# A change to a kernel

A Trainium2 kernel in raw Bass. Each change is traced through the code before it is run; then its result is given, and at the end why.

## The inputs

From the reference program:

~~~python
D_MODEL = 1024
BATCH = 1
SEQ = 256
DEPTH = 2
DEC_BATCH = 1
DEC_SEQ = 1024
PAST_LEN = 256
GRID_W = 64
N_HEADS = 16
HEAD_DIM = D_MODEL // N_HEADS
WIN_H = 8
WIN_W = 16
Q_BW = WIN_W
KEY_BW = 2 * WIN_W
CTX_QBLOCK = 128
D_FF = ((8 * D_MODEL // 3 + 255) // 256) * 256
N_BANDS = 16
PE_DIM = 1 + 2 * N_BANDS
FILT_W = 64
MOD_SHIFT = 0.05
DECAY_MIN = math.log(1e2) / 1.5
DECAY_MAX = math.log(1e2) / 0.3
N_HY = (DEPTH + 1) // 2
N_NA = DEPTH // 2
ALPHA = (2 * DEPTH) ** 0.25
BETA = (8 * DEPTH) ** -0.25
LN_EPS = 1e-5
kernel_name = "hyena_natten_deepnorm_dit_step"
_drawn_inputs = setup_inputs
def setup_inputs(seed: int = 0) -> dict:
    key = jax.random.key(seed)
    ks = iter(jax.random.split(key, 40))
    f32 = jnp.float32
    def nrm(shape, scale):
        return jax.random.normal(next(ks), shape, f32) * scale
    D = D_MODEL
    return {
        "x_prompt": nrm((BATCH, SEQ, D), 1.0),
        "x_sample": nrm((DEC_BATCH, DEC_SEQ, D), 1.0),
        "cache_k": nrm((DEC_BATCH, N_NA, N_HEADS, PAST_LEN, HEAD_DIM), 1.0),
        "cache_v": nrm((DEC_BATCH, N_NA, N_HEADS, PAST_LEN, HEAD_DIM), 1.0),
        "c": nrm((DEC_BATCH, D), 1.0),
        "c_ctx": nrm((D,), 1.0),
        "ada_w": nrm((DEPTH, D, 6 * D), 0.5 * D ** -0.5),
        "ada_b": nrm((DEPTH, 6 * D), 0.02),
        "ln1_g": 1.0 + nrm((DEPTH, D), 0.02),
        "ln1_b": nrm((DEPTH, D), 0.02),
        "ln2_g": 1.0 + nrm((DEPTH, D), 0.02),
        "ln2_b": nrm((DEPTH, D), 0.02),
        "ffn_w_in": nrm((DEPTH, D, 2 * D_FF), D ** -0.5),
        "ffn_w_out": nrm((DEPTH, D_FF, D), BETA * D_FF ** -0.5),
        "hy_w_in": nrm((N_HY, D, 3 * D), D ** -0.5),
        "hy_sconv_w": nrm((N_HY, 3, 3 * D), 3 ** -0.5),
        "hy_sconv_b": nrm((N_HY, 3 * D), 0.02),
        "hy_pe_w1": nrm((N_HY, PE_DIM, FILT_W), PE_DIM ** -0.5),
        "hy_pe_b1": nrm((N_HY, FILT_W), 0.02),
        "hy_pe_w2": nrm((N_HY, FILT_W, FILT_W), FILT_W ** -0.5),
        "hy_pe_b2": nrm((N_HY, FILT_W), 0.02),
        "hy_pe_w3": nrm((N_HY, FILT_W, 2 * D), FILT_W ** -0.5),
        "hy_sin_freq": 1.0 + nrm((N_HY, 2, FILT_W), 0.1),
        "hy_decay": jax.random.uniform(next(ks), (N_HY, 2 * D), f32, DECAY_MIN, DECAY_MAX),
        "hy_bias": nrm((N_HY, D), 1.0),
        "hy_w_out": nrm((N_HY, D, D), BETA * D ** -0.5),
        "na_w_qkv": nrm((N_NA, D, 3 * D), D ** -0.5),
        "na_rpb": nrm((N_NA, N_HEADS, 2 * WIN_H - 1, 2 * WIN_W - 1), 0.1),
        "na_w_out": nrm((N_NA, D, D), BETA * D ** -0.5),
    }
def setup_inputs(seed=0):
    import zlib
    import numpy as np
    out = dict(_drawn_inputs(seed))
    spreads = {}
    factors = {'cache_k': 8.0, 'cache_v': 7.547, 'na_rpb': 64.0}
    for name, (base, spread) in spreads.items():
        noise = np.random.default_rng([zlib.crc32(name.encode()), seed]).standard_normal(out[name].shape)
        drawn = base * np.exp(spread * noise) if base else spread * noise
        out[name] = __import__('jax').numpy.asarray(drawn.astype(out[name].dtype))
    for name, factor in factors.items():
        out[name] = (out[name] * factor).astype(out[name].dtype)
    return out
~~~

## The kernel

This version passes the check below. Parts that the changes do not touch are left out, as marked.

~~~python
import concourse.bass as bass
from concourse import mybir
from collections import namedtuple
from contextlib import ExitStack
import math
import numpy as np
F32 = mybir.dt.float32
F32R = mybir.dt.float32r
BF16 = mybir.dt.bfloat16
ALU = mybir.AluOpType
ACT = mybir.ActivationFunctionType
AX = mybir.AxisListType
D = 1024
KT = D // 128
LS, LP = 1024, 256
TOK = LS + LP
CHUNKS = ((0, 512), (512, 1024), (1024, TOK))
# ... lines 18 to 35 left out
def hyena_natten_step(nc, t):
    ctx = ExitStack()
    with ctx:
        names = [0]
        def sb(name, shape, dt=F32, where=ctx):
            names[0] += 1
            return where.enter_context(nc.sbuf_tensor(f"{name}_{names[0]}", shape, dt))
        def sem(name, where=ctx):
            names[0] += 1
            if where is ctx:
                return ctx.enter_context(nc.semaphore(f"{name}_{names[0]}"))
            handle = nc.alloc_semaphore(f"{name}_{names[0]}")
            stage_sems.append(handle)
            return handle
# ... lines 50 to 142 left out
        with stage() as st:
# ... lines 144 to 197 left out
            dec_ok, pe_k, win_ok, ker_ok, pq_ok, ph_ok, pl_ok, dft, odd_ok, spec_ev, pe_c, mod_ok = [
                sem(n, st) for n in ("dec_ok", "pe_k", "win_ok", "ker_ok", "pq_ok", "ph_ok", "pl_ok", "dft", "odd_ok",
                                 "spec_ev", "pe_c", "mod_ok")]
            coef, xh_ok, xm_ok, xl_p, xl_v = [sem(n, st) for n in ("coef", "xh_ok", "xm_ok", "xl_p", "xl_v")]
            z_ok, conv, cst, s_ok, fold, tr, th_ok, tl_ok, s_out, x0_out, a_in, cb_in, cb_ok, ad_ok = [
                sem(n, st) for n in ("z_ok", "conv", "cst", "s_ok", "fold", "tr", "th_ok", "tl_ok", "s_out", "x0_out",
                                 "a_in", "cb_in", "cb_ok", "ad_ok")]
            a_in = [a_in, sem("a_in1", st)]
# ... lines 206 to 334 left out
            def _(pool):
                pool.memset(meanw[:, :], 1.0 / D)
                pool.memset(eps[:, :], EPS)
                def basis_lo(j):
                    w = basis_width(j)
                    pool.wait_ge(bs_hi, j + 1)
                    pool.tensor_tensor(basis_part(j, 1)[:, 0:w], basis_raw(j), basis_part(j, 0)[:, 0:w].bitcast(F32),
                                       ALU.subtract).then_inc(bs_ok, 1)
                def pq_low(g):
                    pool.wait_ge(ph_ok, g + 1)
                    pool.tensor_tensor(pq_l[g // 10 % 2][:, g % 10, :, :], pq[:, g % 2, :, :],
                                       pq_h[g // 10 % 2][:, g % 10, :, :].bitcast(F32), ALU.subtract).then_inc(pl_ok, 1)
                def w3_low(q):
                    pool.wait_ge(w3_hi, q + 1)
                    pool.tensor_tensor(w3l[q % 2], w3[:, q % 2, :, :], w3h[q % 2].bitcast(F32), ALU.subtract).then_inc(w3_ok, 1)
                def hidden_low(h):
                    c0, c1 = HALVES[h]
                    pool.wait_ge(hs_hi, h + 1)
                    pool.tensor_tensor(hs[64:128, c0:c1], hd2[64:128, c0:c1], hs[64:128, c0:c1].bitcast(F32),
                                       ALU.subtract).then_inc(hs_ok, 1)
# ... lines 355 to 376 left out
                def x_low(k):
                    pool.wait_ge(xm_ok, k + 1)
                    pool.tensor_tensor(xk(k, 1), xr[k // 4][:, k % 4, 1, :], xk(k, 0).bitcast(F32),
                                       ALU.subtract).then_inc(xl_p, 1)
# ... lines 381 to 388 left out
            def _(act):
                def basis_hi(j):
                    act.wait_ge(bs_in[j], 16)
                    act.activation(basis_part(j, 0)[:, 0:basis_width(j)], basis_raw(j), ACT.Copy).then_inc(bs_hi, 1)
# ... lines 393 to 396 left out
                def w3_high(q):
# ... lines 398 to 400 left out
                    act.activation(w3h[q % 2], w3[:, q % 2, :, :], ACT.Copy).then_inc(w3_hi, 1)
# ... lines 402 to 406 left out
                def pq_high(g):
# ... lines 408 to 412 left out
                    act.activation(pq_h[g // 10 % 2][:, g % 10, :, :], pq[:, g % 2, :, :], ACT.Copy).then_inc(ph_ok, 1)
                def odd_half(s):
# ... lines 415 to 417 left out
                    act.activation(odd[s % 2], bank(s)[:, 256:512], ACT.Copy).then_inc(odd_ok, 1)
# ... lines 419 to 428 left out
                def sine(layer, h):
# ... lines 430 to 433 left out
                    else:
                        act.activation(hd2[:, c0:c1], arg[:, c0:c1], ACT.Sin, scale=-TURN).then_inc(sin_ok, 1)
                        act.wait_ge(sin_ok, 2 * layer + h + 1)
                        act.activation(hs[:, c0:c1], hd2[:, c0:c1], ACT.Copy).then_inc(hs_hi, 1)
# ... lines 438 to 480 left out
                def high(i, cc, r):
                    b0, b1, src = TR[r]
                    act.wait_ge(tr, 1 + i * 6 + (3 * cc + r + 1))
                    act.activation(t_h[:, b0:b1, slice(i * 256 + 128 * cc, i * 256 + 128 * cc + 128)],
                                   src[:, 0:128 * (b1 - b0)].rearrange("p (b c) -> p b c", c=128),
                                   ACT.Copy).then_inc(th_ok, 1)
# ... lines 487 to 514 left out
            def _(dve):
                dve.wait_ge(m_in, 64)
                def phase(layer, h):
# ... lines 518 to 528 left out
                    dve.scalar_tensor_tensor(a, c, MAGIC, a, ALU.subtract, ALU.subtract).then_inc(arg_ok, 1)
# ... lines 530 to 537 left out
                def generate(g):
# ... lines 539 to 550 left out
                    dve.tensor_tensor(pq[:, g % 2, 1, :], fwd, tap_b, ALU.subtract).then_inc(pq_ok, 1)
# ... lines 552 to 573 left out
                def x_low(k):
# ... lines 575 to 580 left out
                    if k % 2:
                        dve.wait_ge(xm_ok, k + 1)
                        dve.tensor_tensor(xk(k, 1), r, xk(k, 0).bitcast(F32), ALU.subtract).then_inc(xl_v, 1)
# ... lines 584 to 606 left out
                def low(i, cc, r):
# ... lines 608 to 610 left out
                    dve.tensor_tensor(t_l[:, b0:b1, cs], src[:, 0:128 * (b1 - b0)].rearrange("p (b c) -> p b c", c=128),
                                      t_h[:, b0:b1, cs].bitcast(F32), ALU.subtract).then_inc(tl_ok, 1)
# ... lines 613 to 780 left out
        with stage() as st:
# ... lines 782 to 800 left out
            z_ok, cst, conv, x0_out = [sem(n, st) for n in ("z_ok", "cst", "conv", "x0_out")]
# ... lines 802 to 805 left out
            c_mm, ch_ok, cl_ok, l67_ok, y67_in, h67_ok = [
                sem(n, st) for n in ("c_mm", "ch_ok", "cl_ok", "l67_ok", "y67_in", "h67_ok")]
            g_in, y_out = [sem("g_in0", st), sem("g_in1", st)], [sem("y_out0", st), sem("y_out1", st)]
            pr_ok, y_ok, p_mm = sem("pr_ok", st), sem("y_ok", st), sem("p_mm", st)
            b_in, bh_ok, bl_ok, sx_in, an_ok, yp_ok, ya, yb2, g_ok, ah_ok, al_ok = [
                sem(n, st) for n in ("b_in", "bh_ok", "bl_ok", "sx_in", "an_ok", "yp_ok", "ya", "yb", "g_ok", "ah_ok", "al_ok")]
            sx_in = [sx_in, sem("sx_in1", st)]
# ... lines 813 to 817 left out
            def high_two(act, j):
                c = e0 + 2 + j
                act.wait_ge(w_loaded[c % 2], 16 * (c // 2) + 16)
                act.activation(x2_h[:, j, :], raw[:, c % 2, :], ACT.Copy).then_inc(w_hi, 1)
            def low_two(eng, j):
# ... lines 823 to 825 left out
                eng.tensor_tensor(x2_l[j], raw[:, c % 2, :], x2_h[:, j, :].bitcast(F32),
                                  ALU.subtract).then_inc(w_split, 1)
# ... lines 828 to 878 left out
            def _(pool):
                def add(f, hf):
# ... lines 881 to 883 left out
                    pool.tensor_tensor(y[1], y[1], pr[:, hf, 1, :], ALU.subtract).then_inc(y_ok, 1)
# ... lines 885 to 900 left out
            def _(act):
                def ctx_high(n):
                    act.wait_ge(y_ok, 18 + 2 * (n // 2))
                    act.activation(yc_h[:, n, :], yc[:, n, :], ACT.Copy).then_inc(ch_ok, 1)
# ... lines 905 to 908 left out
                def inverse_high(f):
                    act.wait_ge(b_in, 16 * f + 16)
                    act.activation(piece(ib_h, f), raw_piece(), ACT.Copy).then_inc(bh_ok, 1)
# ... lines 912 to 929 left out
                for j in range(2):
                    act.wait_ge(y67_in, 32)
                    act.activation(wh[:, (e0 + j) % 2, 768:1024], y67[:, j, :], ACT.Copy).then_inc(h67_ok, 1)
# ... lines 933 to 936 left out
                for c in range(8):
# ... lines 938 to 942 left out
                    act.activation(an[:, :], pi[c % 2][1], ACT.Copy).then_inc(an_ok, 1)
# ... lines 944 to 951 left out
                    act.activation(yt[:, LS:TOK], pc[:, 256 * c:256 * c + 256], ACT.Copy).then_inc(yp_ok, 1)
# ... lines 953 to 955 left out
                    act.activation(a_h[:, c, :], yt[:, :], ACT.Copy).then_inc(ah_ok, 1)
            @block.vector
            def _(dve):
# ... lines 959 to 968 left out
                for f in range(10):
# ... lines 970 to 986 left out
                    if f == 8:
                        for j in range(2):
                            dve.wait_ge(h67_ok, j + 1)
                            dve.tensor_tensor(wl[:, (e0 + j) % 2, 768:1024], y67[:, j, :],
                                              wh[:, (e0 + j) % 2, 768:1024].bitcast(F32), ALU.subtract).then_inc(l67_ok, 1)
                    if f < 9:
                        dve.wait_ge(bh_ok, f + 1)
                        dve.tensor_tensor(piece(ib_l, f), raw_piece(), piece(ib_h, f).bitcast(F32),
                                          ALU.subtract).then_inc(bl_ok, 1)
                low_two(dve, 0)
                for n in range(4):
                    dve.wait_ge(ch_ok, n + 1)
                    dve.tensor_tensor(yc_l[:, n, :], yc[:, n, :], yc_h[:, n, :].bitcast(F32), ALU.subtract).then_inc(cl_ok, 1)
                for c in range(8):
# ... lines 1001 to 1006 left out
                    dve.tensor_tensor(yt[:, 1023:511:-1], pi[c % 2][0], an[:, :], ALU.subtract).then_inc(ya, 1)
# ... lines 1008 to 1016 left out
                    dve.tensor_tensor(a_l[:, c, :], yt[:, :], a_h[:, c, :].bitcast(F32), ALU.subtract).then_inc(al_ok, 1)
# ... lines 1018 to 1091 left out
        ORDER = (2, 0, 1)
# ... lines 1093 to 1112 left out
        def qkv_parts(st, e0, place, pg, px, n2, y_out):
# ... lines 1114 to 1119 left out
            c_in = [sem(f"c_in{j}", st) for j in range(4)]
            z_out = [sem(f"z_out{j}", st) for j in range(2)]
            ch_ok, cl_ok, c_out, zf_ok, zh_ok, zl_ok, v_mm, vh_ok, vl_ok, vf_ok = [
                sem(n, st) for n in ("ch_ok", "cl_ok", "c_out", "zf_ok", "zh_ok", "zl_ok", "v_mm", "vh_ok", "vl_ok", "vf_ok")]
            q_e, k_e, b_e, ms_in, ms_ok = [sem(n, st) for n in ("q_e", "k_e", "b_e", "ms_in", "ms_ok")]
# ... lines 1125 to 1202 left out
            def qkv_pool(pool):
                pool.wait_ge(y_out, 16 * 24)
                pool.wait_ge(n2.bc, 3)
                def cache_lo(n):
                    pool.wait_ge(ch_ok, n + 1)
                    pool.tensor_tensor(vwl[:, n, :], (zf, zc)[n // 2][:, n % 2, 0:1024], vwh[:, n, :].bitcast(F32),
                                       ALU.subtract).then_inc(cl_ok, 1)
# ... lines 1210 to 1218 left out
                for k in range(KT):
                    pool.wait_ge(w_hi, EV + k + 1)
                    pool.tensor_tensor(vwl[:, k, :], raw[:, (EV + k) % 2, :], vwh[:, k, :].bitcast(F32),
                                       ALU.subtract).then_inc(w_split, 1)
                for j in range(2):
                    split_lo(pool, EV + 8 + j)
            def qkv_act(act):
# ... lines 1226 to 1228 left out
                for n in range(4):
                    act.wait_ge(c_in[n], 16)
                    act.activation(vwh[:, n, :], (zf, zc)[n // 2][:, n % 2, 0:1024], ACT.Copy).then_inc(ch_ok, 1)
                def tile(i, j, kind):
# ... lines 1233 to 1242 left out
                    if kind == 0:
                        act.activation(blocked(zh[:, j, 0:LS]), zf[:, j, 0:LS].rearrange("p (r j c) -> p r j c", j=4, c=16),
                                       ACT.Copy)
                        act.activation(zh[:, j, LS:TOK], zf[:, j, LS:TOK], ACT.Copy).then_inc(zh_ok, 1)
                    else:
                        act.activation(zh[:, j, :], zf[:, j, :], ACT.Copy).then_inc(zh_ok, 1)
# ... lines 1249 to 1257 left out
                for k in range(KT):
                    c = EV + k
                    act.wait_ge(w_loaded[c % 2], 16 * (c // 2) + 16)
                    act.activation(vwh[:, k, :], raw[:, c % 2, :], ACT.Copy).then_inc(w_hi, 1)
                tile(3, 0, 1)
                tile(3, 1, 1)
                for n in range(20):
# ... lines 1265 to 1267 left out
                    if n in (12, 14, 16):
                        c = n // 2 - 6
                        act.wait_ge(ms_in, 16 * c + 16)
                        act.activation(att[2].rearrange("p a b -> p (a b)")[:, 768 * c:768 * c + 768], m_raw[:, :],
                                       ACT.Copy).then_inc(ms_ok, 1)
# ... lines 1273 to 1278 left out
                    act.activation(zv[m % 2][:, 4 * h:4 * h + 4, 0, :],
                                   pv[h][:, :].rearrange("p (n d) -> p n d", d=128), ACT.Copy).then_inc(vh_ok, 1)
                    if m < 2:
                        act.activation(zf[:, m, 512 * h:512 * h + 512], pv[h][:, :], ACT.Copy).then_inc(vf_ok, 1)
            def qkv_dve(dve):
                def tile(i, j, kind):
                    n = 8 * kind + j
                    dve.wait_ge(zh_ok, i * 2 + (n + 1))
                    if kind == 0:
                        dve.wait_ge(cl_ok, 3 + j)
                        dve.tensor_tensor(blocked(zl[:, j, 0:LS]), zf[:, j, 0:LS].rearrange("p (r j c) -> p r j c", j=4, c=16),
                                          blocked(zh[:, j, 0:LS].bitcast(F32)), ALU.subtract)
                        dve.tensor_tensor(zl[:, j, LS:TOK], zf[:, j, LS:TOK], zh[:, j, LS:TOK].bitcast(F32),
                                          ALU.subtract).then_inc(zl_ok, 1)
                    else:
                        dve.tensor_tensor(zl[:, j, :], zf[:, j, :], zh[:, j, :].bitcast(F32),
                                          ALU.subtract).then_inc(zl_ok, 1)
# ... lines 1296 to 1299 left out
                for n in range(20):
# ... lines 1301 to 1307 left out
                    dve.tensor_tensor(zv[m % 2][:, 4 * h:4 * h + 4, 1, :], pv[h][:, :].rearrange("p (n d) -> p n d", d=128),
                                      zv[m % 2][:, 4 * h:4 * h + 4, 0, :].bitcast(F32), ALU.subtract).then_inc(vl_ok, 1)
            def qkv_first(pe, j, ci, ks=range(KT)):
# ... lines 1311 to 1316 left out
                for k in ks:
                    pe.wait_ge(n2.lo, 8 * ci + k + 1)
                    products(pe, e0 + j, [(k, a_h[:, k, :], a_l[:, k, :], pg[j])], (CHUNKS[ORDER[ci]],),
                             k == 0, k == KT - 1)
            def qkv_pe(pe):
                for j in range(2):
                    for k in range(KT):
                        pe.wait_ge(n2.lo, 16 + k + 1)
                        last = products(pe, e0 + j, [(k, a_h[:, k, :], a_l[:, k, :], pg[j])], (CHUNKS[ORDER[2]],),
                                        k == 0, k == KT - 1)
                    last.then_inc(w_used, 1)
                with pe.Fori(0, 7) as i:
                    for j in range(2):
                        pe.wait_ge(w_split, i * 2 + (e0 + j + 3))
                        pe.wait_ge(zf_ok, i * 2 + (j + 1))
                        products(pe, e0 + j, [(k, a_h[:, k, :], a_l[:, k, :], pg[j]) for k in range(KT)],
                                 CHUNKS).then_inc(w_used, 1)
# ... lines 1334 to 1349 left out
        def stage_rest(layer, e0):
            ef = e0 + E_OUT
            eq = ef + E_FFN
            last_layer = layer == 1
            with stage() as st:
                order2 = ORDER
# ... lines 1356 to 1359 left out
                xt = place("x_t", 0, [128, KT, TOK])
# ... lines 1361 to 1371 left out
                xm_e = place("xm_end", 51200, [128, 2, 512])
                a_f = nc.alloc_sbuf_tensor_at(f"a_hi_f32_l{layer}", [128, KT, TOK], F32, offset=base_a).ap()
                tail = CHUNKS[order2[2]][0]
                diag_e = a_f[:, 0:4, 768:896]
                cm = place("st_in", 101376, [128, 16])
                cv = place("st_var", 101440, [128, 8])
                cd = place("st_sd", 101472, [128, 8])
                cr = place("st_r", 101504, [128, 8])
                acc_a = place("ada_acc", 101536, [128, 10, 2])
                pg = [st.enter_context(nc.psum_tensor(f"ps_r{layer}{g}", [128, 1536], F32)) for g in range(2)]
                px = st.enter_context(nc.psum_tensor(f"ps_x{layer}", [128, 1024], F32))
                x_in = [sem(f"x_in{k}", st) for k in range(KT)]
                xs_ok, coef1, coef2, xa_ok, y_out = [sem(n, st) for n in ("xs_ok", "coef1", "coef2", "xa_ok", "y_out")]
# ... lines 1385 to 1390 stand in the diff
                units1 = [(m, c) for m in range(6) for c in ORDER] + [(m, c) for c in ORDER for m in (6, 7)]
                units2 = [(m, c) for c in order2 for m in range(8)]
                ends1 = {(m, 1): e0 + m + 1 for m in range(8)}
                ends2 = {(3, order2[2]): eq - 2, (7, order2[2]): eq}
                n1, n2 = [NORM(u, e, *[sem(f"n{v}_{f}", st) for f in NORM._fields[2:]])
                          for v, (u, e) in enumerate(((units1, ends1), (units2, ends2)))]
                if not last_layer:
                    qkv_sp_in, qkv_sp, qkv_pool, qkv_act, qkv_dve, qkv_first, qkv_pe = qkv_parts(st, eq, place, pg, px, n2, y_out)
                block = st.enter_context(nc.Block())
                def chunk(ln, ci):
                    return (ORDER if ln is n1 else order2)[ci]
                def width(ln, ci):
                    c0, c1 = CHUNKS[chunk(ln, ci)]
                    return c1 - c0
# ... lines 1405 to 1423 left out
                def _(sp):
                    src = t["x"] if layer == 0 else x_d
                    def load_x(k):
                        sp.dma_start(xt[:, k, :], src[k, :, :]).then_inc(x_in[k], 16)
# ... lines 1428 to 1448 left out
                    def step_in(i, e, r):
                        for j in range(4):
                            load_entry(sp, e + 2 + j, wsrc(at(e + 2 + j - wsh, r, 12)), r, 12)
                            if layer == 0 and r is None and j == 1:
                                sp.wait_ge(n1.stat, 3)
# ... lines 1454 to 1456 left out
                            elif layer == 0 and r is not None:
# ... lines 1458 to 1468 left out
                    if not last_layer:
# ... lines 1470 to 1472 left out
                    for ci in range(3):
                        c0, c1 = CHUNKS[order2[ci]]
                        for k in range(KT):
                            if last_layer:
                                sp.wait_ge(xa_ok, 8 + 8 * ci + k + 1)
                                sp.dma_start(t["y"][k, :, c0:c1], xt[:, k, c0:c1]).then_inc(y_out, 16)
                            else:
# ... lines 1480 to 1482 left out
                                sp.dma_start(x_d[k, :, c0:c1], xt[:, k, c0:c1]).then_inc(y_out, 16)
                    if not last_layer:
# ... lines 1485 to 1487 left out
                def _(pe):
                    def stat(ln, ci):
                        c0, c1 = CHUNKS[chunk(ln, ci)]
                        tiles = width(ln, ci) // 128
# ... lines 1492 to 1497 left out
                        small = pg[1] if last else px
# ... lines 1499 to 1507 left out
                    def means(ln, ci):
                        c0, c1 = CHUNKS[chunk(ln, ci)]
                        if ci == 2:
                            pe.wait_ge(ln.xn, 8 * ci)
                        pe.matmul(px[:, 0:c1 - c0], meanw[:, :], s1[:, c0:c1], start=True, stop=True).then_inc(ln.stat, 1)
                    def spread(ln, ci):
                        pe.wait_ge(ln.dg, ci + 1)
                        w = width(ln, ci)
                        d = (diag if ln is n1 else diag_e)[:, 0:w // 128, :]
                        pe.matmul(px[:, 512:512 + w].rearrange("p (a b) -> p a b", b=128), meanw[:, :], d,
                                  start=True, stop=True).then_inc(ln.bc, 1)
                    def out_unit(m, ci):
                        n = pos(n1, m, ci)
                        c0, c1 = CHUNKS[ORDER[ci]]
# ... lines 1522 to 1547 left out
                    def step_in(i, e, r):
# ... lines 1549 to 1562 left out
                        for j in range(2 if r is None else 0, 4):
# ... lines 1564 to 1569 left out
                            products(pe, e + j, [(k, a_h[:, k, :], a_l[:, k, :], pg[j % 2]) for k in range(KT)],
                                     CHUNKS).then_inc(w_used, 1)
# ... lines 1572 to 1616 left out
                    for ci in range(3):
                        for m in range(8):
# ... lines 1619 to 1625 left out
                            if ci and m == 2:
                                stat(n2, ci - 1)
                            if ci and m == 4:
                                spread(n2, ci - 1)
                    if last_layer:
                        stat(n2, 2)
                        means(n2, 2)
                        spread(n2, 2)
                    else:
                        qkv_first(pe, 0, 0)
                        stat(n2, 2)
# ... lines 1637 to 1644 left out
                def _(act):
                    def square(ln, m, ci):
                        n = pos(ln, m, ci)
                        c0, c1 = CHUNKS[chunk(ln, ci)]
# ... lines 1649 to 1653 left out
                        act.activation(out, xt[:, m, c0:c1], ACT.Square).then_inc(ln.sq, 1)
                    def root(ln, ci):
                        w = width(ln, ci) // 64
                        act.wait_ge(ln.cst, 4 * ci + 4)
                        act.activation(cd[:, 0:w], cv[:, 0:w], ACT.Sqrt, bias=eps[:, :]).then_inc(ln.sd, 1)
                    def modulate(ln, ci, ks):
                        c0, c1 = CHUNKS[chunk(ln, ci)]
                        p = int(c0 >= LS)
                        for k in ks:
                            q = 8 * ci + k
                            act.wait_ge(ln.xn, q + 1)
                            act.activation(a_h[:, k, c0:c1], xt[:, k, c0:c1], ACT.Identity,
# ... lines 1666 to 1668 left out
                            act.activation((xm if ln is n1 else xm_e)[:, q % 2, 0:c1 - c0], xt[:, k, c0:c1], ACT.Identity,
                                           scale=aff[:, 0, k, p:p + 1], bias=aff[:, 1, k, p:p + 1]).then_inc(ln.xm_ok, 1)
                    def final(ci, ks):
                        c0, c1 = CHUNKS[order2[ci]]
                        for k in ks:
                            act.wait_ge(n2.xn, 8 * ci + k + 1)
                            act.activation(xt[:, k, c0:c1], xt[:, k, c0:c1], ACT.Identity, scale=ln_p[:, 4 * layer + 2, k:k + 1],
                                           bias=ln_p[:, 4 * layer + 3, k:k + 1]).then_inc(xa_ok, 1)
                    for k in range(KT):
                        act.wait_ge(x_in[k], 16)
                        if layer == 0:
                            act.activation(xt[:, k, :], xt[:, k, :], ACT.Copy, scale=ALPHA).then_inc(xs_ok, 1)
                        else:
                            act.activation(xt[:, k, :], xt[:, k, :], ACT.Identity, scale=axs[:, 0, k:k + 1],
# ... lines 1683 to 1711 left out
                    def end_high(j):
# ... lines 1713 to 1715 left out
                        act.activation(end_slot(a_h, j), end_raw(c), ACT.Copy).then_inc(w_hi, 1)
                    def step_in(i, e, r):
                        for k in range(2):
                            act.wait_ge(w_used, at(e + 2 * k + 1, r, 12))
                            if not (r is None and k == 0):
# ... lines 1721 to 1727 left out
                            act.activation(hh[:, i % 2, k, :], sg[:, :], ACT.Copy).then_inc(hh_ok, 1)
                            if r == 4 and i == 2 and k == 1:
                                end_high(1)
                            else:
                                split_hi(act, e + 3 + 2 * k, r, 12)
                            if r is None:
                                for n in range(4 * k, 4 * k + 4):
                                    act.activation(xt[:, n, :], xt[:, n, :], ACT.Identity, scale=axs[:, 0, n:n + 1],
                                                   bias=axs[:, 1, n:n + 1]).then_inc(xa_ok, 1)
                                if layer == 0 and k == 0:
                                    act.wait_ge(cb_in, 32)
                                    act.activation(cb[:, :, :], cb[:, :, :], ACT.Silu).then_inc(cb_ok, 1)
                    def step_out(i, e, r):
                        for j in range(2):
# ... lines 1742 to 1747 stand in the diff
                        else:
                            modulate(n2, ci, ks)
                    for ci in range(3):
                        for m in range(8):
                            square(n2, m, ci)
# ... lines 1753 to 1764 stand in the diff
                    if not last_layer:
                        qkv_act(act)
                @block.gpsimd
                def _(pool):
                    def add_x(ln, m, ci):
                        n = pos(ln, m, ci)
                        c0, c1 = CHUNKS[chunk(ln, ci)]
                        a = adds(ln, n)
                        if m:
                            pool.wait_ge(ln.acc, n + 1)
                            if a:
                                pool.wait_ge(ln.s1_ok, a)
                            prev = xt[:, 0, c0:c1] if m == 1 else s1[:, c0:c1]
                            pool.tensor_tensor(s1[:, c0:c1], prev, xt[:, m, c0:c1], ALU.add).then_inc(ln.s1_ok, 1)
                    def low(ln, ci, ks):
                        c0, c1 = CHUNKS[chunk(ln, ci)]
                        for k in ks:
# ... lines 1782 to 1784 left out
                            pool.tensor_tensor(a_l[:, k, c0:c1], (xm if ln is n1 else xm_e)[:, q % 2, 0:c1 - c0], a_h[:, k, c0:c1].bitcast(F32),
                                               ALU.subtract).then_inc(ln.lo, 1)
# ... lines 1787 to 1806 left out
                    def step_in(i, e, r):
                        for k in range(2):
                            split_lo(pool, e + 2 + 2 * k, r, 12)
                            if r == 4 and i == 2 and k == 1:
                                split_lo(pool, e + 3 + 2 * k, r, 12)
                                c0, c1 = CHUNKS[order2[0]]
                                pool.wait_ge(hh_ok, 2 * FC)
                                pool.tensor_tensor(hl[:, 0, k, c0:c1], sg[:, c0:c1], hh[:, 0, k, c0:c1].bitcast(F32),
                                                   ALU.subtract).then_inc(hl_e, 1)
                                pool.tensor_tensor(hl[:, 0, k, 0:LS], sg[:, 0:LS], hh[:, 0, k, 0:LS].bitcast(F32),
                                                   ALU.subtract).then_inc(hl_ok, 1)
                                pool.wait_ge(w_split, eq - 1)
                                pool.wait_ge(w_hi, eq)
                                pool.tensor_tensor(end_slot(a_l, 1), end_raw(eq - 1), end_slot(a_h, 1).bitcast(F32),
                                                   ALU.subtract).then_inc(w_split, 1)
                                continue
                            pool.wait_ge(hh_ok, at(2 * i + k + 1, r, 4))
                            pool.tensor_tensor(hl[:, i % 2, k, :], sg[:, :], hh[:, i % 2, k, :].bitcast(F32),
                                               ALU.subtract).then_inc(hl_ok, 1)
                            split_lo(pool, e + 3 + 2 * k, r, 12)
                    def step_out(i, e, r):
                        for j in range(2):
# ... lines 1829 to 1841 stand in the diff
                        low(n2, 2, range(8))
                        qkv_pool(pool)
                @block.vector
                def _(dve):
                    def accumulate(ln, m, ci):
                        n = pos(ln, m, ci)
                        c0, c1 = CHUNKS[chunk(ln, ci)]
                        p = int(c0 >= LS)
                        if ln.units[n] in ln.ends:
                            dve.wait_ge(w_used, ln.ends[ln.units[n]])
                        else:
                            dve.wait_ge(ln.prod, sum(u not in ln.ends for u in ln.units[:n + 1]))
                        tile = layer * 48 + (G1 if ln is n1 else G2) * 8 + m
                        dve.scalar_tensor_tensor(xt[:, m, c0:c1], bank(n, c1 - c0), mod[:, tile, p:p + 1],
                                                 xt[:, m, c0:c1], ALU.mult, ALU.add).then_inc(ln.acc, 1)
                    def add_square(ln, m, ci):
                        n = pos(ln, m, ci)
                        c0, c1 = CHUNKS[chunk(ln, ci)]
# ... lines 1860 to 1866 left out
                    def variance(ln, ci):
                        w = width(ln, ci) // 64
                        if ci == 2:
                            dve.wait_ge(stat_e, 1 + (ln is n2))
                        else:
                            dve.wait_ge(ln.stat, ci + 1)
                        small = pg[1] if ci == 2 else px
# ... lines 1874 to 1877 left out
                        dve.tensor_tensor(cv[:, 0:w], cm[:, w:2 * w], cv[:, 0:w], ALU.subtract).then_inc(ln.cst, 1)
                        dve.wait_ge(ln.cst, 4 * ci + 3)
                        dve.tensor_scalar(cv[:, 0:w], cv[:, 0:w], 0.0, None, ALU.max).then_inc(ln.cst, 1)
                    def inverse(ln, ci):
                        w = width(ln, ci) // 64
                        tiles = w // 2
                        dve.wait_ge(ln.sd, ci + 1)
                        dve.reciprocal(cr[:, 0:w], cd[:, 0:w]).then_inc(ln.rc, 1)
                        dve.wait_ge(ln.rc, ci + 1)
                        if ci:
                            dve.wait_ge(ln.bc, ci)
                        dve.scalar_tensor_tensor((diag if ln is n1 else diag_e)[:, 0:tiles, :], ident[:, :].unsqueeze(1).to_broadcast([128, tiles, 128]),
                                                 float(D), cr[:, 0:w:2].unsqueeze(2).to_broadcast([128, tiles, 128]),
# ... lines 1891 to 1905 stand in the diff
                        for q in range(2):
                            if n or q or r is not None:
                                dve.wait_ge(done, at(2 * n + q + (r is not None), r, 20))
                            dve.tensor_tensor_reduce(out=px[:, :], in0=w[:, :], in1=vec[:, q, :], scale=1.0, scalar=0.0,
                                                     op0=ALU.mult, op1=ALU.add,
                                                     accum_out=acc_a[:, n, q:q + 1]).then_inc(done, 1)
                    if layer == 0:
                        modulation(dve, coef1, layer, SC2, SH2, 4 * layer)
                    for m in range(6):
                        for ci in range(3):
# ... lines 1916 to 1961 left out
                    def step_in(i, e, r):
                        for k in range(2):
                            if layer == 0 and r is not None:
# ... lines 1965 to 1979 left out
                            if r == 4 and i == 2 and k == 1:
                                dve.wait_ge(w_hi, eq - 1)
                                dve.wait_ge(w_split, eq - 2)
                                dve.tensor_tensor(end_slot(a_l, 0), end_raw(eq - 2), end_slot(a_h, 0).bitcast(F32),
                                                  ALU.subtract).then_inc(w_split, 1)
                    def step_out(i, e, r):
# ... lines 1986 to 1989 left out
                        for m in range(8):
# ... lines 1991 to 1996 left out
                            for p, (p0, p1) in enumerate(PARTS):
                                ins = dve.scalar_tensor_tensor(xt[:, m, p0:p1], pg[m % 2][:, p0:p1], gate[:, p:p + 1],
                                                               xt[:, m, p0:p1], ALU.mult, ALU.add)
                            ins.then_inc(out_ok, 1)
                    rounds(step_in, step_out, False)
                    if not last_layer:
# ... lines 2003 to 2023 left out
                    if not last_layer:
# ... lines 2025 to 2028 left out
        with stage() as st:
# ... lines 2030 to 2040 left out
            stat = place("stat", 62464, [128, 4, 4])
# ... lines 2042 to 2048 left out
            kq_in = [sem("kq_in0", st), sem("kq_in1", st)]
            b_in = [sem("bias_in0", st), sem("bias_in1", st)]
            v_in = [sem(f"v_in{n}", st) for n in range(8)]
            bm_ok, turn, turn_v = [sem(n, st) for n in ("bm_ok", "turn", "turn_v")]
            s_mm, sm_ok, p_exp, rr_ok, pn_ok = [sem(n, st) for n in ("s_mm", "sm_ok", "p_exp", "rr_ok", "pn_ok")]
            tl_mm, tc_mm, hl_ok, hc_ok, ll_ok, lc_ok, pv_mm, oh_ok, ol_ok = [
                sem(n, st) for n in ("tl_mm", "tc_mm", "hl_ok", "hc_ok", "ll_ok", "lc_ok", "pv_mm", "oh_ok", "ol_ok")]
# ... lines 2056 to 2080 left out
            def width(u):
                return 640 if local(u) else 256
# ... lines 2083 to 2220 left out
            def _(act):
# ... lines 2222 to 2225 left out
                def high_local(i, u):
# ... lines 2227 to 2229 left out
                    act.activation(p_loc(pth, u), ps_l[u % 2][:, 0:384].rearrange("p (b n) -> p b n", n=128),
                                   ACT.Copy).then_inc(hl_ok, 1)
                def high_ctx(i, g):
# ... lines 2233 to 2235 left out
                    act.activation(p_ctx(pth, g), ps_c[:, :].rearrange("p (b n) -> p b n", n=128),
                                   ACT.Copy).then_inc(hc_ok, 1)
                def out_high(i, g):
                    act.wait_ge(pv_mm, group_at(i, PV0 + g + 1))
                    dst, src = views(a_h, i, g)
                    act.activation(dst, src, ACT.Copy).then_inc(oh_ok, 1)
# ... lines 2242 to 2260 left out
            def _(pool):
                def bias_mask(i, u):
# ... lines 2263 to 2271 left out
                    pool.tensor_tensor(bm[:, u % 2, 256:640].rearrange("p (r c) -> p r c", c=32),
                                       mask[:, 3 * half + BIAS_T[j], :].rearrange("p (r c) -> p r c", c=32),
                                       backwards(bias[:, hh, 4 * half:4 * half + 12, 31 - x:63 - x]),
                                       ALU.subtract).then_inc(bm_ok, 1)
                def norm(i, u):
# ... lines 2277 to 2279 left out
                    pool.tensor_scalar(p, p, stat[:, u % 4, 2:3], 1.0, ALU.mult, ALU.mult).then_inc(pn_ok, 1)
# ... lines 2281 to 2299 left out
            def _(dve):
                def minima(i, u):
# ... lines 2302 to 2311 left out
                    dve.tensor_tensor_reduce(out=pb[:, u % U % 4, 0:w], in0=ps_s[u % 2][:, 0:w], in1=bm[:, u % 2, 0:w],
                                             scale=1.0, scalar=3.0e38, op0=ALU.add, op1=ALU.min,
                                             accum_out=stat[:, u % 4, 0:1]).then_inc(sm_ok, 1)
# ... lines 2315 to 2318 left out
                def low_local(i, u):
                    dve.wait_ge(hl_ok, local_at(i, locals_before(u) + 1))
                    dve.tensor_tensor(p_loc(ptl, u), ps_l[u % 2][:, 0:384].rearrange("p (b n) -> p b n", n=128),
                                      p_loc(pth, u).bitcast(F32), ALU.subtract).then_inc(ll_ok, 1)
                def low_ctx(i, g):
                    dve.wait_ge(hc_ok, group_at(i, g + 1))
                    dve.tensor_tensor(p_ctx(ptl, g), ps_c[:, :].rearrange("p (b n) -> p b n", n=128),
                                      p_ctx(pth, g).bitcast(F32), ALU.subtract).then_inc(lc_ok, 1)
                def out_low(i, g):
# ... lines 2328 to 2330 left out
                    dve.tensor_tensor(dst, src, hi.bitcast(F32), ALU.subtract).then_inc(ol_ok, 1)
# ... lines 2332 to 2379 left out
    ln = np.stack([g[n][l] for l in range(2) for n in ("ln1_g", "ln1_b", "ln2_g", "ln2_b")]).reshape(8, 8, 128)
# ... lines 2381 to 2486 left out
~~~

## The check

Each version is built for the chip and then run in the instruction-level simulator with its race detector on. The run must end, and the outputs must be finite and agree with the reference within bounds. A version can fail by a data race, a semaphore race, a deadlock, NaN or inf, wrong values, a read of memory that it has not written, or a refusal by the build. The simulator fills memory that was never written with NaN and refuses most reads of bytes that still belong to an earlier tile.

## Change 1, to the kernel above

~~~diff
--- before.py
+++ after.py
@@ -1385,6 +1385,7 @@
                 silu, gated, hh_ok, hl_ok, out_mm, out_ok = [
                     sem(n, st) for n in ("silu", "gated", "hh_ok", "hl_ok", "out_mm", "out_ok")]
                 hl_e, stat_e = sem("hl_e", st), sem("stat_e", st)
+                mean_c, sub_p = sem("mean_c", st), sem("sub_p", st)
                 cb_in, cb_ok, aw_in, ad_ok, aw_in2, ad_ok2, md_ok, md_r = [
                     sem(n, st) for n in ("cb_in", "cb_ok", "aw_in", "ad_ok", "aw_in2", "ad_ok2", "md_ok", "md_r")]
                 aw_in = [aw_in, sem("aw_in1", st)]
@@ -1742,6 +1743,10 @@
                             if not (r == 4 and i == 1):
                                 split_hi(act, e + 2 + j, r, 12)
                     rounds(step_in, step_out)
+                    def mean_copy(ci):
+                        act.wait_ge(n2.stat, ci + 1)
+                        w = width(n2, ci)
+                        act.activation(xm_e[:, ci % 2, 0:w], px[:, 0:w], ACT.Copy).then_inc(mean_c, 1)
                     def end_part(ci, ks):
                         if last_layer:
                             final(ci, ks)
@@ -1753,12 +1758,16 @@
                             if ci == 2 and m % 4 == 3 and not last_layer:
                                 split_hi(act, eq + m // 4, used=eq - 2 + 2 * (m // 4))
                             if ci and m == 2:
+                                if last_layer:
+                                    mean_copy(ci - 1)
                                 root(n2, ci - 1)
                             if ci == 1 and m == 3 and not last_layer:
                                 act.wait_ge(coef2, 5)
                             if ci == 1 and m >= 4 or ci == 2 and m in (4, 5):
                                 end_part(ci - 1, range(2 * m - 8, 2 * m - 6))
                     end_part(1, range(4, 6))
+                    if last_layer:
+                        mean_copy(2)
                     root(n2, 2)
                     end_part(1, range(6, 8))
                     end_part(2, range(8))
@@ -1829,13 +1838,23 @@
                             if not (r == 4 and i == 1):
                                 split_lo(pool, e + 2 + j, r, 12)
                     rounds(step_in, step_out)
+                    def centre(ci, k):
+                        c0, c1 = CHUNKS[order2[ci]]
+                        pool.wait_ge(mean_c, ci + 1)
+                        pool.tensor_tensor(xt[:, k, c0:c1], xt[:, k, c0:c1], xm_e[:, ci % 2, 0:c1 - c0],
+                                           ALU.subtract).then_inc(sub_p, 1)
                     for ci in range(3):
                         for m in range(8):
                             add_x(n2, m, ci)
+                            if last_layer and ci and 3 <= m < 7:
+                                centre(ci - 1, m + 1)
                             if not last_layer and (ci == 1 and m >= 4 or ci == 2 and m == 4):
                                 low(n2, ci - 1, range(2 * m - 8, 2 * m - 6))
                             if not last_layer and ci == 2 and m == 3:
                                 split_lo(pool, eq)
+                    if last_layer:
+                        for k in range(4, 8):
+                            centre(2, k)
                     if not last_layer:
                         split_lo(pool, eq + 1)
                         low(n2, 1, range(2, 8))
@@ -1891,15 +1910,22 @@
                                                  ALU.mult, ALU.mult).then_inc(ln.dg, 1)
                     def normalise(ln, ci, k0):
                         c0, c1 = CHUNKS[chunk(ln, ci)]
+                        shared_out = last_layer and ln is n2
                         if k0 == 0:
                             dve.wait_ge(ln.stat, ci + 1)
+                            if shared_out:
+                                dve.wait_ge(mean_c, ci + 1)
                         for k in (k0, k0 + 1):
-                            dve.tensor_tensor(xt[:, k, c0:c1], xt[:, k, c0:c1], px[:, 0:c1 - c0],
-                                              ALU.subtract).then_inc(ln.xc, 1)
+                            if not (shared_out and k >= 4):
+                                dve.tensor_tensor(xt[:, k, c0:c1], xt[:, k, c0:c1], px[:, 0:c1 - c0],
+                                                  ALU.subtract).then_inc(ln.xc, 1)
                         if k0 == 0:
                             dve.wait_ge(ln.bc, ci + 1)
                         for k in (k0, k0 + 1):
-                            dve.wait_ge(ln.xc, 8 * ci + k + 1)
+                            if shared_out and k >= 4:
+                                dve.wait_ge(sub_p, 4 * ci + k - 3)
+                            else:
+                                dve.wait_ge(ln.xc, (4 if shared_out else 8) * ci + k + 1)
                             dve.tensor_tensor(xt[:, k, c0:c1], xt[:, k, c0:c1], px[:, 512:512 + c1 - c0],
                                               ALU.mult).then_inc(ln.xn, 1)
                     def ada_row(n, w, vec, done, r=None):
~~~

### Trace

1. The diff, in order.
- New semaphores `mean_c` and `sub_p`.
- ACT gains `mean_copy(ci)`: it reads `px[:, 0:w]` and writes `xm_e[:, ci % 2, 0:w]`.
- ACT calls it at m == 2 of chunks 1 and 2, and once more before `root(n2, 2)`, on the last layer only.
- Pool gains `centre(ci, k)` for k = 4..7: `xt` minus `xm_e`, incrementing `sub_p`.
- DVE `normalise` waits on `mean_c`, subtracts only k = 0..3 when `shared_out`, and multiplies k = 4..7 after `sub_p`.

2. Legality and values. `px` is 1024 fp32 columns, two PSUM banks. ACT may read PSUM and writes SBUF here. Pool's `centre` has operands `xt` and `xm_e` only, both SBUF, which respects the PSUM page of the Trainium skill: GpSimd has no PSUM access. The shapes are 256 or 512 columns on each side. `ACT.Copy` from F32 to F32 carries the mean unchanged, and the subtract is the same operation as before. The mean in `px` is the same in every partition row as `meanw` spreads it, so one copy serves all k.

3. Counts. `mean_c` gets one increment per chunk: at ci=1 it becomes 1, at ci=2 it becomes 2, and at the end 3. `centre(ci, k)` waits for ci+1. `sub_p` gets 4 per chunk. DVE waits `4 * ci + k - 3`: for ci=0, k=4 that is 1, and k=7 gives 4; for ci=1, k=4 gives 5; for ci=2, k=7 gives 12. The Pool total is 4+4+4 = 12. `xc` now gets four per chunk: ci=1, k=0 waits 5 and k=3 waits 8, the last waits 12. `xn` still gets eight per chunk, so `means(n2, 2)` waiting on 16 and `final` up to 24 keep their counts. Each of these semaphores is incremented by one engine only.

4. Does each `centre` have its k, once? In the loop `3 <= m < 7` gives k = 4, 5, 6, 7 for chunk ci-1; after the loop k = 4..7 for chunk 2. All twelve are there.

5. Could `centre` change `xt` before someone has finished with the old value? `centre(0, 4)` needs `mean_c >= 1`, which ACT raises after `n2.stat >= 1`, which PE's `means` raises after reading the chunk's finished `s1`. The sum in `s1` includes all eight `xt` tiles, and each was added after DVE's `ln.acc`. The squares feed the same statistics, though the PE waits at lines 1492 to 1497 are left out. The old DVE subtraction rested on `ln.stat` alone, and the new Pool access inherits it through ACT. The concurrent `add_x` and `accumulate` touch the next chunk's columns, which are disjoint.

6. Do ACT and DVE meet in a PSUM bank? DVE reads `px[:, 0:c1 - c0]` only after `mean_c >= ci + 1`, thus after the copy has finished. `variance` reads `small = px` for ci < 2. For the 512-wide chunk the mean fills all of the first bank, so live statistics there would be overwritten; they have to be in the second. ACT on the first bank and DVE on the second are different banks, which the skill's PSUM page allows. `spread` writes columns 512 and up, also the second bank.

7. Can PE overwrite the mean while ACT is copying? `means(n2, 2)` waits `xn >= 16`. The chunk 1 products need DVE past `mean_c >= 2`, so the copy is over. For chunk 1 the corresponding wait is at lines 1492 to 1497, left out; with `xn >= 8` the same argument holds.

8. Slot reuse in `xm_e`. `mean_copy(2)` writes slot 0, which `centre(0, ...)` read. It follows `stat >= 3`, which follows `xn >= 16`, which follows DVE's waits up to `sub_p >= 8`. All chunk 0 reads are complete. Slot 1 is written once.

9. Other owners of `xm_end` at 51200, 4096 bytes. `xt` ends at 8 * 1280 * 4 = 40960. Layer 0 writes this buffer from `modulate(n2, 0, ...)` during chunk 1, while chunk 2 products still run, so long-lived inputs of those products are not there in that layout. In the last layer `modulate(n2, ...)` and `low(n2, ...)` do not run, so no second user of the name exists. The other placements are left out.

10. Can Pool and DVE block each other inside the loop? `centre(0, 4)` stands after `add_x(n2, 3, 1)`, which needs DVE's accumulate of unit (3, 1). `centre(0, 7)` needs accumulate (6, 1). DVE's calls of `normalise` are at lines 2003 to 2023, left out. ACT takes `final` for k = 4, 5 at m = 6 and k = 6, 7 at m = 7 in chunk 1, each after its square of that m. With DVE following that rhythm, k = 4 and 5 need at most accumulate (4, 1), and k = 6 and 7 need accumulate (6, 1), both already issued. No cycle appears there.

11. The last chunk on ACT. `mean_copy(2)` now stands before `root(n2, 2)`. It needs `stat >= 3`, so `means(n2, 2)`, so `xn >= 16`, so `normalise(n2, 1, 6)` on DVE. Before the change `root(n2, 2)` needed only `cst >= 12`, and `variance(n2, 2)` works from `stat_e` and `pg[1]`, independent of `px`. Suspicion: would DVE issue `inverse(n2, 2)`, which waits on `sd >= 3`, ahead of `normalise(n2, 1, 6)`? Then DVE waits on root, root on the copy, the copy on PE, and PE on DVE: a hang. The deciding order is left out. If `variance` precedes and `inverse` follows that last normalise, overlapping the square root with work, the chain ends: normalise finishes, PE writes means, ACT copies and roots, and DVE proceeds. The printed lines show no cycle.

12. Tail. Pool after the loop waits `mean_c >= 3` and runs k = 4..7. DVE waits `sub_p` 9..12 after `bc >= 3`; PE `spread(n2, 2)` needs `dg`, from `inverse`, from root. Nothing on Pool waits for these. `final(2, ...)` follows `xn`, and the stores follow `xa_ok`.

13. Weighing. Counts, slots, banks and operands close. The riskiest new access is the early `mean_copy(2)` in front of `root(n2, 2)`; a hang needs an unprinted DVE order. The riskiest memory access, the overwrite of `xm_e` slot 0, is closed by `xn >= 16` in `means`. The forecast is a pass, with a hang as the main alternative.

Verdict before the run: it passes the check (chance of passing: 66 in 100).

### Result

The version passed the check. It also gave the right result on a Trainium2 chip.

## Why change 1 passed

A near version failed with a data race:

~~~text
PsumBankConflict: PSUM bank conflict (core 0): Activation READ(ps_x1) and the earlier DVE READ(ps_x1) both use PSUM bank 6, partitions 0-31, and nothing orders them: the earlier instruction is DVE instruction #2535 and engine Activation is only synchronized with DVE instructions through #2531.
Prior Instruction I-32412 : DVE TensorTensor out=[dt.float32@x_t_l1_24592_set+1792:[[10240, 128], [1, 512]]] in=[dt.float32@x_t_l1_24592_set+1792:[[10240, 128], [1, 512]], dt.float32@ps_x1_set:[[1024, 128], [1, 512]]] op=AluOpType.subtract  update:S[n1_xc_318]++1
[cut]
~~~

From that version to this one:

~~~diff
--- before.py
+++ after.py
@@ -1767,7 +1767,7 @@
                                 end_part(ci - 1, range(2 * m - 8, 2 * m - 6))
                     end_part(1, range(4, 6))
-                    root(n2, 2)
                     if last_layer:
                         mean_copy(2)
+                    root(n2, 2)
                     end_part(1, range(6, 8))
                     end_part(2, range(8))
@@ -1914,4 +1914,6 @@
                         if k0 == 0:
                             dve.wait_ge(ln.stat, ci + 1)
+                            if shared_out:
+                                dve.wait_ge(mean_c, ci + 1)
                         for k in (k0, k0 + 1):
                             if not (shared_out and k >= 4):
~~~

The easiest place to break is the mean in `px`, because two engines now read it. PE's `means` raises `stat`, and both ACT's `mean_copy` and DVE's `normalise` start from that semaphore. `stat` orders each after PE but not against each other. The deciding rule comes from the Trainium skill's PSUM page: two engines on one bank and quadrant collide, reads against reads included. The message applies the same rule.

Here DVE also executes `dve.wait_ge(mean_c, ci + 1)` before its first subtraction. `mean_c` rises when the ACT copy completes, so the reads cannot overlap.

The near version lacked that wait. It also had `mean_copy(2)` after `root(n2, 2)`; the diff moves the copy, but the `mean_c` wait alone orders the two reads in either position. Its message names ACT reading `ps_x1` against a DVE `subtract` that reads `ps_x1` and updates `n1_xc_318`. In the code's numbering from 0, that is the `xc` of `n2`. The offset 1792 is 1280 + 512, so the tile is k = 1 with columns from 512. That is the third chunk in `ORDER`, so the ACT access is likely `mean_copy(2)`.

The remaining `px` reads of `normalise` are the multiplies over columns 512 and up, in the other bank. Pool never touches PSUM: it reads the SBUF copy `xm_e` after `mean_c`, and DVE multiplies k = 4 to 7 only after `sub_p`. The counts meet exactly: 3 for `mean_c`, 12 each for `xc` and `sub_p`, 24 for `xn`.

The trace in hindsight. The forecast was right. Step 6 decided it: it asked whether ACT and DVE meet in a bank and closed that with the `mean_c` wait. Steps 3, 7 and 8 closed the counts, the PE overwrite and slot 0 of `xm_e`. Step 6 placed the small statistics in the second bank by inference. Step 7 for chunk 1, step 9 on other placements, step 10 on the DVE rhythm and step 11 on the order of `variance`, `inverse` and the last `normalise` rested on left-out lines. The pass settles the hang doubts of steps 10 and 11 for this build, and shows no conflict from the placements. Step 13 ranked the early `mean_copy(2)` as the riskiest access, whereas the near run broke at the shared read.

To carry over. When a change gives a second engine a read of a PSUM tile that another engine already reads, check for a semaphore between the two readers; both waiting on the producer leaves them unordered, and reads of one bank and quadrant collide.
